# RWKV-7 time mixing plus S5 scan block with gated output projection

A Trainium2 kernel in Tile, and a series of changes to it. Each change is traced through the code, then its result is given.

The kernel streams projection jobs over four 512-token blocks: each `Job` multiplies split hi/lo weights with the normalised input (or, in `stage_a`, the `ya_d` block) held in `hhi` and `hlo`, and yields between groups of matmuls. A unit loop of 24 slots per step runs `scan`, `prep2`, `prep1` and `post2` for 32 (head pair, block) units and advances the job stream `gm` by a credit of `rate` per slot. Evacuations wait in `late` and subtractions in `rest_`; `flush()` and `settle()` issue them around every stream yield made while a job runs. Pools of one to three slots per tag, the `need` conditions and the counters in `DONE` keep the stream from overrunning the units. After the loop, `s5_run` handles the state-space branch together with the remaining `stage_a` jobs, and a final phase mixes both branches into the output.

## The inputs

The reference program's inputs, by name, type and shape:

~~~text
x: float32 [1, 2048, 1024]
norm_g: float32 [1, 1024]
w_in: float32 [1, 1024, 7296]
mu_shift: float32 [1, 3200]
w0: float32 [1, 1024]
w_up: float32 [1, 64, 1024]
a0: float32 [1, 1024]
a_up: float32 [1, 64, 1024]
k_k: float32 [1, 1024]
k_a: float32 [1, 1024]
r_k: float32 [1, 16, 64]
lnx_g: float32 [1, 1024]
lnx_b: float32 [1, 1024]
lam_re: float32 [1, 32, 64]
lam_im: float32 [1, 32, 64]
log_dt: float32 [1, 32]
b_re: float32 [1, 32, 64, 16]
b_im: float32 [1, 32, 64, 16]
c_re: float32 [1, 32, 16, 64]
c_im: float32 [1, 32, 16, 64]
d_skip: float32 [1, 32, 16]
w_glu: float32 [1, 512, 1024]
b_glu: float32 [1, 1024]
p_a: float32 [1, 1024, 1024]
p_b: float32 [1, 512, 1024]
w_out: float32 [1, 1024, 1024]
final_g: float32 [1024]
~~~

## The kernel

This version passes the check below. Parts that the changes do not touch are left out, as marked.

~~~python
import math
from contextlib import ExitStack
import concourse.bass as bass
import concourse.tile as tile
from concourse import mybir
from concourse._compat import with_exitstack
from concourse.masks import make_identity
F32 = mybir.dt.float32
F32R = mybir.dt.float32r
AF = mybir.ActivationFunctionType
ALU = mybir.AluOpType
PSUM = bass.MemoryType.PSUM
DRAM = bass.MemoryType.DRAM
P = 128
T = 2048
D = 1024
NP = 8
TB = 512
NTB = T // TB
C = 64
NC = TB // C
G = 32
GB = 4
SC = 8
NCH = T // SC
EH = math.exp(-0.5)
MAGIC = 12582912.0
RATE = 7.4
SETUP = 2
SKIP = ()
SOLVE = 3
# ... lines 32 to 37 left out
def tile_rwkv7_s5_block(
# ... lines 39 to 41 left out
    norm_g: bass.AP,
    w_in: bass.AP,
    mu_shift: bass.AP,
    w0: bass.AP,
# ... lines 46 to 68 left out
):
# ... lines 70 to 74 left out
    const = ctx.enter_context(tc.tile_pool(name="const", bufs=1))
    wp = ctx.enter_context(tc.tile_pool(name="wp", bufs=2))
    psg = ctx.enter_context(tc.tile_pool(name="psg", bufs=2, space=PSUM))
    psm = ctx.enter_context(tc.tile_pool(name="psm", bufs=3, space=PSUM))
    dram = ctx.enter_context(tc.tile_pool(name="dram", bufs=1, space=DRAM))
    def dtile(name, shape):
        return dram.tile(shape, F32, tag=name, name=name)
# ... lines 82 to 89 left out
    def ctile(name, shape, dt=F32):
        return const.tile(shape, dt, tag=name, name=name)
# ... lines 92 to 94 left out
    ones = wp.tile([P, 4, P], F32, tag="raw", name="ones")[:, 0, :]
# ... lines 96 to 115 left out
    prows = wp.tile([P, 4, P], F32, tag="raw", name="prows")[0:101, 0, :]
# ... lines 117 to 123 left out
    pps = psm.tile([P, 512], F32, tag="m", name="pps")
# ... lines 125 to 136 left out
    def mu(i):
        return prm[:, i:i + 1]
    def omm(i):
        return pd[:, i:i + 1]
    def col(base, i, tl=None):
        tl = prm if tl is None else tl
        return tl[:, base + i:base + i + 1]
    def dma_w(src, nk, name):
        raws = []
        for a in range(0, nk, 4):
            raw = wp.tile([P, 4, P], F32, tag="raw", name=f"raw_{name}_{a}")
            pool.dma_start(out=raw, in_=src[a * P:(a + 4) * P, :].rearrange("(k p) c -> p k c", p=P))
            raws.append(raw)
        return raws
    rest_ = []
    def split_later(hi, lo, src):
        act.copy(hi, src)
        rest_.append(lambda: dve.tensor_tensor(out=lo, in0=src, in1=hi.bitcast(F32), op=ALU.subtract))
    def split_w(raw, name, later=False):
        hi = wp.tile([P, 4, P], F32R, tag="whi", bufs=3, name=f"whi_{name}")
        lo = wp.tile([P, 4, P], F32R, tag="wlo", bufs=3, name=f"wlo_{name}")
        (split_later if later else split)(hi, lo, raw)
        return hi, lo
    def load_w(src, nk, name):
        return [split_w(raw, f"{name}_{i}") for i, raw in enumerate(dma_w(src, nk, name))]
# ... lines 162 to 170 left out
    def gemm(ps, w, xs, nk):
        for _ in gemm_g(ps, w, xs, nk):
            pass
    def split(hi, lo, src, scale=None):
        if scale is None:
            act.copy(hi, src)
            dve.tensor_tensor(out=lo, in0=src, in1=hi.bitcast(F32), op=ALU.subtract)
        else:
            act.activation(out=hi, in_=src, func=AF.Copy, scale=scale)
            dve.scalar_tensor_tensor(out=lo, in0=src, scalar=scale, in1=hi.bitcast(F32), op0=ALU.mult, op1=ALU.subtract)
    phr = ctx.enter_context(ExitStack())
    hp = phr.enter_context(tc.tile_pool(name="hp", bufs=2, side="right"))
    ph1 = ExitStack()
    if True:
        one = ph1.enter_context(tc.tile_pool(name="one", bufs=1))
        up = ph1.enter_context(tc.tile_pool(name="up", bufs=2))
        u1 = ph1.enter_context(tc.tile_pool(name="u1", bufs=1))
        sm = ph1.enter_context(tc.tile_pool(name="sm", bufs=3))
        phz = ph1.enter_context(ExitStack())
        zp = phz.enter_context(tc.tile_pool(name="zp", bufs=3))
        pst = ph1.enter_context(tc.tile_pool(name="pst", bufs=2, space=PSUM))
        pso = ph1.enter_context(tc.tile_pool(name="pso", bufs=1, space=PSUM))
        drx = ph1.enter_context(tc.tile_pool(name="drx", bufs=2, space=DRAM))
        carry = one.tile([P, 25], F32, tag="carry", name="carry")
        pool.memset(carry, 0.0)
        ust = one.tile([P, NP, C], F32, tag="ust", name="ust")
        pool.memset(ust, 0.0)
        HS = (slice(0, 64), slice(64, 128))
        def drain(g):
            for _ in g:
                pass
        selr = one.tile([P, 32], F32, tag="selr", name="selr")
# ... lines 203 to 205 left out
        onec = one.tile([P, 1], F32, tag="onec", name="onec")
        pool.memset(onec, 1.0)
        def c3(t):
            return t.rearrange("p (c t) -> p c t", t=C)
        H, XW, XA, Z, GT, U = {}, {}, {}, {}, {}, {}
        def phase_a(tb, early):
            hhi = hp.tile([P, 8, TB], F32R, tag="hhi", name=f"hhi{tb}")
            hlo = hp.tile([P, 8, TB], F32R, tag="hlo", name=f"hlo{tb}")
            H[tb] = (hhi, hlo)
            def front(j, xs):
                t0 = tb * TB + j * P
                ss = sm.tile([P, 2], F32, tag="ss", name=f"ss_{tb}_{j}")
                for q in range(2):
                    if early:
                        xf = zp.tile([P, TB], F32, tag="rk"[q], name=f"x_{tb}_{j}_{q}")
                    else:
                        xf = u1.tile([P, TB], F32, tag="xh", bufs=2, name=f"x_{tb}_{j}_{q}")
                    sp.dma_start(out=xf, in_=x[t0:t0 + P, 512 * q:512 * q + 512])
                    xs.append(xf)
                yield
                for q in range(2):
                    junk = psm.tile([P, 512], F32, tag="m", name=f"junk_{tb}_{j}_{q}")
                    act.activation(out=junk, in_=xs[q], func=AF.Square, accum_out=ss[:, q:q + 1])
                dve.tensor_tensor(out=ss[:, 0:1], in0=ss[:, 0:1], in1=ss[:, 1:2], op=ALU.add)
                dve.tensor_scalar(out=ss[:, 0:1], in0=ss[:, 0:1], scalar1=1.0 / D, scalar2=1e-6, op0=ALU.mult, op1=ALU.add)
                pool.tensor_tensor(out=ss[:, 0:1], in0=ss[:, 0:1], in1=mhalf, op=ALU.pow)
                yield
                for q in range(2):
                    dve.tensor_scalar(out=xs[q], in0=xs[q], scalar1=ss[:, 0:1], scalar2=None, op0=ALU.mult)
                yield
            def back(j, xs):
                pss = []
                for q in range(2):
                    ps = psm.tile([P, 4, P], F32, tag="m", name=f"tps_{tb}_{j}_{q}")
                    for i in range(4):
                        pe.transpose(ps[:, i, :], xs[q][:, i * P:(i + 1) * P], ident)
                    pss.append(ps)
                    xv = xs[q].rearrange("p (k c) -> p k c", c=P)
                    dve.tensor_tensor(out=xv, in0=ps, in1=prm[:, 93 + 4 * q:97 + 4 * q].unsqueeze(2).to_broadcast([P, 4, P]), op=ALU.mult)
                for q in range(2):
                    split_later(hhi[:, 4 * q:4 * q + 4, j * P:(j + 1) * P], hlo[:, 4 * q:4 * q + 4, j * P:(j + 1) * P], xs[q].rearrange("p (k c) -> p k c", c=P))
            if early:
                nx = []
                drain(front(0, nx))
                yield
                for j in range(TB // P):
                    cur, nx = nx, []
                    if j + 1 < TB // P:
                        drain(front(j + 1, nx))
                    back(j, cur)
                    settle()
                    yield
            else:
                for j in range(TB // P):
                    cur = []
                    yield from front(j, cur)
                    back(j, cur)
                    yield
        def shift(ps, dst, ci):
            act.activation(out=dst, in_=ps, func=AF.Copy, scale=omm(ci))
            def rest():
                dve.scalar_tensor_tensor(out=dst[:, 1:TB], in0=ps[:, 0:TB - 1], scalar=mu(ci), in1=dst[:, 1:TB], op0=ALU.mult, op1=ALU.add)
                dve.scalar_tensor_tensor(out=dst[:, 0:1], in0=carry[:, ci:ci + 1], scalar=mu(ci), in1=dst[:, 0:1], op0=ALU.mult, op1=ALU.add)
                act.copy(carry[:, ci:ci + 1], ps[:, TB - 1:TB])
            rest_.append(rest)
        late = []
        DONE = dict(r=0, v=0)
        units = [(p, tb) for half in range(2) for p in range(NP) for tb in (2 * half, 2 * half + 1)]
        NU = len(units)
        def flush():
            for _ in range(len(late)):
                late.pop(0)()
        def settle():
            for _ in range(len(rest_)):
                rest_.pop(0)()
        class Job:
            def __init__(self, src, tbs, name, fin):
                self.src, self.tbs, self.name, self.fin = src, tbs, name, fin
                self.raws, self.w, self.bg, self.end, self.pre, self.need = None, [], None, None, None, None
            def dma(self):
                if self.raws is None:
                    self.raws = dma_w(self.src, 8, self.name)
            def split(self, i):
                self.dma()
                while len(self.w) <= i:
                    self.w.append(split_w(self.raws[len(self.w)], f"{self.name}_{len(self.w)}", True))
            def run(self):
                pss = [psg.tile([P, TB], F32, tag="g", name=f"p{self.name}_{tb}") for tb in self.tbs]
                if self.pre:
                    self.pre()
                for a in range(2):
                    self.split(a)
                    hi, lo = self.w[a]
                    for i, tb in enumerate(self.tbs):
                        xhi, xlo = H[tb]
                        ps = pss[i]
                        for k in range(4):
                            kk_ = 4 * a + k
                            pe.matmul(ps, hi[:, k, :], xhi[:, kk_, :], start=(kk_ == 0), stop=False)
                            pe.matmul(ps, hi[:, k, :], xlo[:, kk_, :], start=False, stop=False)
                            pe.matmul(ps, lo[:, k, :], xhi[:, kk_, :], start=False, stop=(kk_ == 7))
                            if k == 1:
                                if self.bg:
                                    next(self.bg, None)
                                yield
                        if a == 1:
                            late.append(lambda tb=tb, ps=ps: self.fin(tb, ps))
                        if self.bg:
                            next(self.bg, None)
                        if self.end and a == 1 and tb == self.tbs[-1]:
                            drain(self.end)
                        yield
        def stream(js):
            js = list(js)
            js[0].split(1)
            settle()
            js[1].dma()
            for i, j in enumerate(js):
                nxt = js[i + 1] if i + 1 < len(js) else None
                nx2 = js[i + 2] if i + 2 < len(js) else None
                while j.need and not j.need():
                    yield 1
                ny = 4 * len(j.tbs)
                for y, _ in enumerate(j.run()):
                    if y == ny // 4 and nxt:
                        nxt.split(0)
                    if y == ny - 2:
                        if nxt:
                            nxt.split(1)
                        if nx2:
                            nx2.dma()
                    flush()
                    yield
                    settle()
            flush()
            settle()
            flush()
            settle()
        def with_bg(js, g, gap):
            def spaced():
                for _ in g:
                    for _ in range(gap):
                        yield
            b = spaced()
            for j in js:
                j.bg = b
            js[-1].end = b
            return js
        def lora(tbs):
            def fin(tb, ps):
                zl = u1.tile([P, TB], F32, tag="sq", bufs=2, name=f"zl{tb}")
                shift(ps, zl, 24)
                XW[tb] = hp.tile([P, TB], F32R, tag="xw", name=f"xw{tb}")
                XA[tb] = hp.tile([P, TB], F32R, tag="xa", name=f"xa{tb}")
                def more():
                    act.activation(out=zl[0:64], in_=zl[0:64], func=AF.Tanh)
                    act.copy(XA[tb][64:128], zl[64:128])
                    act.copy(XW[tb][0:64], zl[0:64])
                    def last():
                        dve.tensor_tensor(out=XA[tb][0:64], in0=zl[64:128], in1=XA[tb][64:128].bitcast(F32), op=ALU.subtract)
                        dve.tensor_tensor(out=XW[tb][64:128], in0=zl[0:64], in1=XW[tb][0:64].bitcast(F32), op=ALU.subtract)
                    rest_.append(last)
                late.append(more)
            j = Job(w_in[:, 3072:3200], tbs, f"lora{tbs[0]}", fin)
            j.need = lambda: tbs[0] < 2 or DONE["r"] > 12 + tbs[0]
            return [j]
        def rkv(p, tbs):
            jobs = []
            for i, key in enumerate(("r", "k", "v")):
                def fin(tb, ps, i=i, key=key):
                    dst = zp.tile([P, TB], F32, tag=key, name=f"z{key}{tb}_{p}")
                    shift(ps, dst, i * 8 + p)
                    rest_.append(lambda: Z.__setitem__((p, tb, key), dst))
                j = Job(w_in[:, i * D + p * P:i * D + (p + 1) * P], tbs, f"{key}{p}{tbs[0]}", fin)
                last = units.index((p, tbs[-1]))
                j.need = lambda key=key, last=last: last - 3 < DONE["v" if key == "v" else "r"]
                jobs.append(j)
            return jobs
        base = {"u": 4224, "ga": 3200, "gb": 4736, "ma": 5248, "mb": 6272}
        def extra(kind, i, tbs):
            c0 = base[kind] + i * P
            def fin(tb, ps):
                nm = f"{kind}{i}_{tb}"
                t = u1.tile([P, TB], F32, tag="sq", bufs=2, name="ex" + nm)
                if kind == "gb" or kind == "ga":
                    act.activation(out=t, in_=ps, func=AF.Tanh, scale=0.5)
                    def rest():
                        GA.add((kind, i, tb))
                        dve.scalar_tensor_tensor(out=t, in0=t, scalar=1.0, in1=ps, op0=ALU.add, op1=ALU.mult)
                        pool.dma_start(out=(gb_d if kind == "gb" else ga_d)[tb][i * P:(i + 1) * P, :], in_=t)
                    rest_.append(rest)
                elif kind == "u":
                    tv, pv_ = t.rearrange("p (s c) -> p s c", s=SC), ps.rearrange("p (c s) -> p s c", s=SC)
                    for s in range(SC):
                        act.copy(tv[:, SC - 1 - s, :], pv_[:, s, :])
                    pool.dma_start(out=us_d[i][:, :, tb * 64:(tb + 1) * 64], in_=t.rearrange("p (s c) -> p s c", s=SC))
                else:
                    act.activation(out=t, in_=ps, func=AF.Tanh, scale=0.5)
                    dst = sa_d if kind == "ma" else sb_d
                    pool.dma_start(out=dst[tb][i * P:(i + 1) * P, :], in_=t)
            return Job(w_in[:, c0:c0 + P], tbs, f"{kind}{i}{tbs[0]}", fin)
        SP = {"sg": (u1, "sq", 2), "xh": (u1, "xh", 2)}
        def stile(kind, name):
            pl, tag, n = SP[kind]
            return pl.tile([P, TB], F32, tag=tag, bufs=n, name=name)
        def load_ya(tb):
            hhi = hp.tile([P, 8, TB], F32R, tag="hhi", name=f"yhi{tb}")
            hlo = hp.tile([P, 8, TB], F32R, tag="hlo", name=f"ylo{tb}")
            H[NTB + tb] = (hhi, hlo)
            for k in range(8):
                raw = stile("xh", f"yraw{tb}_{k}")
                sp.dma_start(out=raw, in_=ya_d[tb][k * P:(k + 1) * P, :])
                yield
                split_later(hhi[:, k, :], hlo[:, k, :], raw)
                yield
        def stage_a(m, tbs):
            sgs = {}
            def pre():
                for tb in tbs:
                    sgs[tb] = stile("sg", f"sg{m}_{tb}")
                    sp.dma_start(out=sgs[tb], in_=sa_d[tb][m * P:(m + 1) * P, :])
            def fin(key, ps):
                tb = key - NTB
                dve.scalar_tensor_tensor(out=sgs[tb], in0=sgs[tb], scalar=1.0, in1=ps, op0=ALU.add, op1=ALU.mult)
                sp.dma_start(out=pa_d[tb][m * P:(m + 1) * P, :], in_=sgs[tb])
            j = Job(p_a[:, m * P:(m + 1) * P], tuple(NTB + tb for tb in tbs), f"pa{m}_{tbs[0]}", fin)
            j.pre = pre
            j.need = lambda: DONE["r"] == NU
            return j
        LW = {}
        GA = set()
        def lora_dma(p):
            lraw = wp.tile([P, 2, P], F32, tag="lraw", bufs=1, name=f"lraw_{p}_{len(LW)}")
            for i, src in enumerate((w_up, a_up)):
                for j in range(2):
                    sp.dma_start(out=lraw[64 * j:64 * j + 64, i, :], in_=src[0, :, p * P:(p + 1) * P])
            return lraw
        def lora_w(p, half, lraw):
            n = f"_{p}_{half}"
            lhi = wp.tile([P, 2, P], F32R, tag="lhi", bufs=1, name="lhi" + n)
            llo = wp.tile([P, P], F32R, tag="llo", bufs=1, name="llo" + n)
# ... lines 447 to 450 left out
        def prep1(p, tb):
# ... lines 452 to 456 left out
            psi = psm.tile([P, TB], F32, tag="m", name="psi" + n)
            pe.matmul(psi, lhi[:, 1, :], xa, start=True, stop=False)
            pe.matmul(psi, llo[64:128, :], xa[64:128, :], start=False, stop=True)
            th = u1.tile([P, TB], F32, tag="tha", name="tha" + n)
            act.activation(out=th, in_=psi, func=AF.Tanh, bias=col(33, p, pd), scale=0.5)
            psw = psm.tile([P, TB], F32, tag="m", name="psw" + n)
            pe.matmul(psw, lhi[:, 0, :], xw, start=True, stop=False)
            pe.matmul(psw, llo[0:64, :], xw[0:64, :], start=False, stop=True)
            g = u1.tile([P, TB], F32, tag="G", name="G" + n)
# ... lines 466 to 468 left out
            sq = u1.tile([P, TB], F32, tag="sq", bufs=2, name="sq" + n)
            act.activation(out=sq, in_=k, func=AF.Square, scale=col(41, p))
            yield
            kh = u1.tile([P, TB], F32, tag="kh", name="kh" + n)
# ... lines 473 to 476 left out
            eg = u1.tile([P, TB], F32, tag="eG", name="eG" + n)
# ... lines 478 to 481 left out
            pss = psm.tile([P, TB], F32, tag="m", name="pss" + n)
# ... lines 483 to 486 left out
            dd = sm.tile([P, NC], F32, tag="dd", name="dd" + n)
# ... lines 488 to 490 left out
            bk = u1.tile([P, NC, 3, C], F32, tag="BK", name="BK" + n)
# ... lines 492 to 497 left out
            dec = sm.tile([P, NC, 1], F32, tag="dec", name="dec" + n)
            dve.tensor_copy(dec, c3(eg)[:, :, C - 1:C])
            ar = up.tile([P, NC, 2 * C], F32, tag="AR", bufs=3, name="AR" + n)
# ... lines 501 to 507 left out
        def post1(p, tb):
            n = f"_{p}_{tb}"
            u = U[p, tb]
            po = u["po"]
            y = u1.tile([P, TB], F32, tag="y", name="y" + n)
            act.copy(y, po)
            u["y"] = y
        def post1b(p, tb):
            n = f"_{p}_{tb}"
            u = U[p, tb]
            sq = u1.tile([P, TB], F32, tag="ysq", name="ysq" + n)
            act.activation(out=sq, in_=u["y"], func=AF.Square)
            u["ysq"] = sq
            gt = GT[p, tb] = u1.tile([P, TB], F32, tag="gt", name="gt" + n)
            sp.dma_start(out=gt, in_=ga_d[tb][p * P:(p + 1) * P, :])
        def bcast2(dst, src):
            for h in range(2):
                sp.dma_start(out=dst[HS[h]], in_=src[h].partition_broadcast(64))
        def sums(a, b, i):
            ps = psm.tile([P, TB], F32, tag="m", name=f"sums{i}")
# ... lines 528 to 531 left out
            rows = u1.tile([P, TB], F32, tag="ysq", name=f"rows{i}")
            yield
            sd = drx.tile([4, TB], F32, tag="sd", name=f"sd{i}")
            sd2 = drx.tile([2, TB], F32, tag="sd2", name=f"sd2{i}")
# ... lines 536 to 541 left out
            if b:
                cmp_ = sm.tile([P, 8], F32, tag="cmp", name=f"cmp{i}")
                sp.dma_start(out=cmp_, in_=sd[0:2].rearrange("r (a b) -> (r a) b", b=8))
            if a:
                rkb = U[a]["rkb"] = up.tile([P, TB], F32, tag="rkv", bufs=3, name=f"rkb{i}")
                bcast2(rkb, sd[2:4])
            yield
            if b:
# ... lines 550 to 552 left out
                rs = U[b]["rs"] = u1.tile([P, TB], F32, tag="ysq", name=f"rs{i}")
# ... lines 554 to 572 left out
        def prep2(p, tb):
# ... lines 574 to 576 left out
            at = up.tile([P, NC, 2, 2 * C], F32, tag="AT", name="AT" + n)
            ld = drx.tile([2, 2, NC, 32, 32], F32, tag="ld", name="ld" + n)
            for c2 in range(NC // 4):
                pas = [psm.tile([P, 4, 2 * C], F32, tag="m", name=f"A{n}_{c2}_{h}") for h in range(2)]
# ... lines 581 to 598 left out
            ix = u1.tile([P, 32, 32], F32, tag="IX", name="IX" + n)
# ... lines 600 to 602 left out
            bt = up.tile([P, NC, 2, C], F32, tag="BT", name="BT" + n)
            for h in range(2):
                pb = psm.tile([P, NC, C], F32, tag="m", name=f"pb{n}_{h}")
# ... lines 606 to 609 left out
            su = up.tile([P, NC, P], F32, tag="SU", name="SU" + n)
            u.update(su=su, at=at, bt=bt)
            pv = psm.tile([P, NC, C], F32, tag="m", name="pv" + n)
# ... lines 613 to 620 left out
            rf = u1.tile([P, 8, 32], F32, tag="RF", name="RF" + n)
            tm = u1.tile([P, 8, 32], F32, tag="TM", name="TM" + n)
# ... lines 623 to 634 left out
            rd = drx.tile([2, 2, NC, 8, 4, 32], F32, tag="rd", name="rd" + n)
# ... lines 636 to 638 left out
            r64 = up.tile([P, NC, C], F32, tag="R64", name="R64" + n)
# ... lines 640 to 648 left out
            t11 = u1.tile([P, NC, 32], F32, tag="TM", name="T11" + n)
            zt = u1.tile([P, NC, 32], F32, tag="RF", name="ZT" + n)
# ... lines 651 to 653 left out
            pz = psm.tile([P, TB], F32, tag="m", name="pz" + n)
# ... lines 655 to 664 left out
            pr = psm.tile([P, TB], F32, tag="m", name="pr" + n)
# ... lines 666 to 673 left out
        def scan(p, tb):
# ... lines 675 to 677 left out
            po = u["po"] = pso.tile([P, TB], F32, tag="o", name="po" + n)
            for c in range(NC):
                dec = decs[:, c, :]
                cur = su[:, c, :]
                px = pst.tile([P, 512], F32, tag="st", name=f"px{n}_{c}")
                for h in range(2):
                    pe.matmul(px[HS[h], 0:C], at[:, c, h, 0:C], cur[:, HS[h]], start=True, stop=True)
                rh = sm.tile([P, C], F32, tag="rh", name=f"rh{n}_{c}")
                dve.tensor_copy(rh, px[:, 0:C])
                us = sm.tile([P, C], F32, tag="us", name=f"us{n}_{c}")
# ... lines 688 to 693 left out
                pu = pst.tile([P, 512], F32, tag="st", name=f"pu{n}_{c}")
# ... lines 695 to 699 left out
                pn = pst.tile([P, 512], F32, tag="st", name=f"pn{n}_{c}")
# ... lines 701 to 713 left out
        MU, AD, SU = ALU.mult, ALU.add, ALU.subtract
        S5 = {}
        def tt(o_, a, b, op):
            dve.tensor_tensor(out=o_, in0=a, in1=b, op=op)
        def ts(o_, a, s1, op0, s2=None, op1=None):
            if op1 is None:
                dve.tensor_scalar(out=o_, in0=a, scalar1=s1, scalar2=None, op0=op0)
            else:
                dve.tensor_scalar(out=o_, in0=a, scalar1=s1, scalar2=s2, op0=op0, op1=op1)
        def s5_setup(s5):
            def st(name, shape=None):
                return s5.tile(shape or [P, G], F32, tag=name, name=name)
            lam = u1.tile([G, 2, 2, C], F32, tag="kh", name="lamrows")
# ... lines 727 to 731 left out
            x1 = u1.tile([P, G, 16], F32, tag="tha", name="x1")
            x2 = u1.tile([P, G, 16], F32, tag="G", name="x2")
            tb3 = u1.tile([P, G, 16], F32, tag="eG", name="tb3")
# ... lines 735 to 737 left out
            for i, s in enumerate((c_re, c_im)):
                cr = u1.tile([P, 4, C], F32, tag=("gt", "ysq")[i], name=f"cl{i}") if False else s5.tile([P, 4, C], F32, tag=f"cl{i}", name=f"cl{i}")
# ... lines 740 to 743 left out
            kd = S5["kd"] = dram.tile([G, 16, 15, 16], F32, tag="kd", name="kd")
# ... lines 745 to 756 left out
            for i, t_ in enumerate((lr, li)):
                ps = psm.tile([P, 512], F32, tag="m", name=f"lamps{i}")
# ... lines 759 to 762 left out
            ki = s5.tile([P, G], mybir.dt.int32, tag="ki", name="ki")
# ... lines 764 to 825 left out
            HG = G // 2
# ... lines 827 to 886 left out
            for i, cr in enumerate(crs):
                for a in range(4):
                    ps = psm.tile([P, 512], F32, tag="m", name=f"cps{i}_{a}")
# ... lines 890 to 892 left out
                    if i == 0:
                        act.copy(cst1[0:64, gs, :], src)
                        act.activation(out=cst2[64:128, gs, :], in_=src, func=AF.Copy, scale=-1.0)
                    else:
                        act.activation(out=cst1[64:128, gs, :], in_=src, func=AF.Copy, scale=-1.0)
                        act.activation(out=cst2[0:64, gs, :], in_=src, func=AF.Copy, scale=-1.0)
                    yield
            ts(x2[0:64], x2[0:64], -1.0, MU)
            bst1 = S5["bst1"] = st("bst1", [P, G, 16])
            bst2 = S5["bst2"] = st("bst2", [P, G, 16])
            def bc(f):
                return f.unsqueeze(2).to_broadcast([P, G, 16])
            tt(bst1, x1, bc(fr), MU)
            tt(tb3, x2, bc(fi), MU)
# ... lines 907 to 912 left out
            yield
            dsel = S5["dsel"] = st("dsel", [P, G, 16])
            tt(dsel, hsel.unsqueeze(1).to_broadcast([P, G, 16]), bc(dcol), MU)
            yield
        def s5_run():
            ph2 = ExitStack()
            sb = ph2.enter_context(tc.tile_pool(name="s5b", bufs=2))
            s1 = ph2.enter_context(tc.tile_pool(name="s5c", bufs=1))
            psy = ph2.enter_context(tc.tile_pool(name="psy", bufs=3, space=PSUM))
            SP["sg"] = (sb, "sg", 3)
            SP["xh"] = (sb, "xh", 2)
            kd, plr, pli, rho, e9, p4 = (S5[k] for k in ("kd", "plr", "pli", "rho", "e9", "p4"))
            cst1, cst2, bst1, bst2, dsel = (S5[k] for k in ("cst1", "cst2", "bst1", "bst2", "dsel"))
            NB = G // GB
            CE, CW, TB_ = {}, {}, {}
            def tables_e(B):
                cw = s1.tile([P, 2, GB, NCH + 1], F32, tag="cw", name=f"cw{B}")
                gs = slice(GB * B, GB * B + GB)
                for i in range(2):
                    act.copy(cw[:, i, :, 0:9], e9[:, :, i, gs].rearrange("p m g -> p g m"))
                yield
                m, q = 8, 0
                while m < NCH:
                    lo, nw = cw[:, :, :, 1:m + 1], cw[:, :, :, m + 1:2 * m + 1]
                    shp = [P, 2, GB, m]
                    er = p4[:, q, 0:1, gs].unsqueeze(3).to_broadcast(shp)
                    ei = p4[:, q, 1:2, gs].unsqueeze(3).to_broadcast(shp)
                    tmp = s1.tile([P, 2, GB, NCH // 2], F32, tag="cwt", name=f"cwt{B}_{m}")
                    tt(tmp[:, :, :, 0:m], lo, ei, MU)
                    yield
                    tt(nw, lo, er, MU)
                    yield
                    tt(nw[:, 0], nw[:, 0], tmp[:, 1, :, 0:m], SU)
                    yield
                    tt(nw[:, 1], nw[:, 1], tmp[:, 0, :, 0:m], AD)
                    yield
                    m, q = 2 * m, q + 1
                CW[B] = cw
                yield
            def spread(b):
                ce = CE[b] = sb.tile([P, 2, GB, NCH + 1], F32, tag="ce", name=f"ce{b}")
                for j in range(2):
                    sp.dma_start(out=ce[HS[j]], in_=CW[b // 2][HS[b % 2]])
            def tables_m(b):
                gs = slice(GB * b, GB * b + GB)
                n = f"_{b}"
                shp = [P, GB, 16, SC]
                def pw(t_, lo_):
                    return t_[:, lo_:lo_ + SC, gs].rearrange("p s g -> p g s").unsqueeze(2).to_broadcast(shp)
                def cf(t_):
                    return t_[:, gs, :].unsqueeze(3).to_broadcast(shp)
                def comb(dst, lo_, c_a, c_b):
                    tmp = s1.tile(shp, F32, tag="tmp", name=f"tmp{n}_{lo_}")
                    tt(dst, pw(plr, lo_), cf(c_a), MU)
                    yield
                    tt(tmp, pw(pli, lo_), cf(c_b), MU)
                    yield
                    tt(dst, dst, tmp, AD)
                    yield
                ur_ = sb.tile([P, GB, NCH], F32, tag="uR", name="uR" + n)
                r0 = 64 * (b % 2)
                sp.dma_start(out=ur_, in_=us_d[b // 2][r0:r0 + 64].rearrange("(g h) s c -> (h s) g c", h=16))
                i1 = s1.tile(shp, F32, tag="i1", name="i1" + n)
                yield from comb(i1, 0, bst1, bst2)
                kps = psm.tile([P, GB, 16], F32, tag="m", name="kps" + n)
                for g in range(GB):
                    pe.matmul(kps[:, g, :], i1[:, g].rearrange("p h s -> p (h s)"), cst1[:, GB * b + g, :], start=True, stop=True)
                ps = psm.tile([P, GB, P], F32, tag="m", name="mps" + n)
                for g in range(GB):
                    pe.transpose(ps[:, g, :], i1[:, g].rearrange("p h s -> p (h s)"), ident)
                yield
                m1 = sb.tile([P, GB, P], F32, tag="m1", name="m1" + n)
                m2 = sb.tile([P, GB, P], F32, tag="m2", name="m2" + n)
                act.copy(m1, ps)
                act.copy(m2[:, :, 0:64], ps[:, :, 64:128])
                act.activation(out=m2[:, :, 64:128], in_=ps[:, :, 0:64], func=AF.Copy, scale=-1.0)
                ks = s1.tile([P, GB, 16], F32, tag="ks", name="ks" + n)
                tt(ks, kps, dsel[:, gs, :], AD)
                for g in range(GB):
                    sp.dma_start(out=kd[GB * b + g, :, 7:15, :].rearrange("h s k -> h s k"), in_=ks[:, g, :])
                yield
                tg = s1.tile([P, GB, P], F32, tag="tg", name="tg" + n)
                for s in range(SC):
                    sp.dma_start(
                        out=tg.rearrange("(h s) g x -> s h g x", s=SC)[s],
                        in_=kd[gs, :, s:s + SC, :].rearrange("g h t k -> h g (t k)"))
                o1 = sb.tile(shp, F32, tag="o1", name="o1" + n)
                o2 = sb.tile(shp, F32, tag="o2", name="o2" + n)
                yield from comb(o1, 1, cst1, cst2)
                act.copy(o2[0:64], o1[64:128])
                act.activation(out=o2[64:128], in_=o1[0:64], func=AF.Copy, scale=-1.0)
                yield
                yield
                tk = sb.tile(shp, F32, tag="tk", name="tk" + n)
                act.copy(tk.rearrange("p g k t -> p g t k"), tg.rearrange("p g (t k) -> p g t k", k=16))
                TB_[b] = (ur_, m1, m2, o1, o2, tk)
                yield
            PX, PX2, PY = {}, {}, {}
            def head(j):
                b, g = divmod(j, GB)
                ur_, m1, m2 = TB_[b][:3]
                px = PX[j] = psm.tile([P, 2, NCH], F32, tag="m", name=f"px{j}")
                pe.matmul(px[:, 0, :], m1[:, g, :], ur_[:, g, :], start=True, stop=True)
                pe.matmul(px[:, 1, :], m2[:, g, :], ur_[:, g, :], start=True, stop=True)
            def middle(j):
# ... lines 1018 to 1021 left out
                xa_ = sb.tile([P, NCH], F32, tag="xa", name=f"xa{j}")
                xb_ = sb.tile([P, NCH], F32, tag="xb", name=f"xb{j}")
# ... lines 1024 to 1028 left out
                pp = sb.tile([P, NCH + 1], F32, tag="pp", name=f"pp{j}")
# ... lines 1030 to 1033 left out
                ya_ = sb.tile([P, NCH], F32, tag="ya", name=f"ya{j}")
                yb_ = sb.tile([P, NCH], F32, tag="yb", name=f"yb{j}")
# ... lines 1036 to 1039 left out
            YO = {}
            def tail(j):
                b, g = divmod(j, GB)
                ur_, _, _, o1, o2, tk = TB_[b]
                if j % 2 == 0:
                    PY[j // 2] = psy.tile([P, 2, NCH], F32, tag="y", name=f"py{j}")
# ... lines 1046 to 1048 left out
                pe.matmul(py, o1[:, g].rearrange("p k t -> p (k t)"), ya_, start=False, stop=False)
                pe.matmul(py, o2[:, g].rearrange("p k t -> p (k t)"), yb_, start=False, stop=True)
            def gelu(j):
                b, g = divmod(2 * j, GB)
                y = PY.pop(j)
                q = sb.tile([P, 2, NCH], F32, tag="q", name=f"q{j}")
# ... lines 1055 to 1061 left out
                if g == 0:
                    YO[b] = s1.tile([P, GB, NCH], F32, tag="yo", name=f"yo{b}")
# ... lines 1064 to 1069 left out
            gm = stream(with_bg([stage_a(m, (2,)) for m in range(2)], load_ya(3), 1) + [stage_a(m, (3,)) for m in range(2)]
                        + [stage_a(m, (2, 3)) for m in range(2, 8)])
            ly = load_ya(2)
            te = tables_e(0)
            tm = tables_m(0)
            for _ in range(60):
                next(te, None)
                next(tm, None)
                next(ly, None)
                settle()
            drain(te)
            spread(0)
            drain(tm)
            drain(ly)
            settle()
            head(0)
            gel = []
            credit, rate = 0.0, 84.0 / (G * 5)
            te = tm = none
            for j in range(G + 3):
                b, g = divmod(j, GB)
                if g == 0 and b + 1 < NB:
                    drain(tm)
                    tm = tables_m(b + 1)
                    if b % 2 == 0:
                        spread(b + 1)
                        if b + 2 < NB:
                            te = tables_e(b // 2 + 1)
                if g == 2 and b % 2 and b + 1 < NB:
                    drain(te)
                    spread(b + 1)
                mid = middle(j) if j < G else none
                for step in range(5):
                    next(mid, None)
                    if step == 0 and j + 1 < G:
                        if (j + 1) % GB == 0:
                            drain(tm)
                        head(j + 1)
                    if step == 2 and 1 <= j <= G:
# ... lines 1109 to 1121 left out
            for q in gel:
                drain(q)
            drain(gm)
            ph2.close()
        units = [(p, tb) for half in range(2) for p in range(NP) for tb in (2 * half, 2 * half + 1)]
        NU = len(units)
# ... lines 1128 to 1130 left out
        rest = rest[1:]
        for q, m in zip(range(4, 8), (2, 3, 2, 3)):
            exs += [("ga", q)] + rest[:m]
            rest = rest[m:]
        exs += rest
        h0, h1 = (0, 1), (2, 3)
        jobs = []
        it = iter(exs)
        def take(n, tbs):
            return [extra(*next(it), tbs) for _ in range(n)]
        pro = lora(h0) + rkv(0, h0)
        pro2 = take(6, h0) + rkv(1, h0)
        for q, ne in zip(range(2, 8), (3, 4, 4, 4, 3, 2)):
            jobs += take(ne, h0) + rkv(q, h0)
        xs = list(it)
        jobs += [extra(*e, (0,)) for e in xs]
        jobs += with_bg([extra(*e, (1,)) for e in xs], phase_a(2, False), 1)
        jobs += with_bg(lora((2,)) + rkv(0, (2,)), phase_a(3, False), 1) + lora((3,)) + rkv(0, (3,))
        it = iter(exs)
        for q, ne in zip(range(1, 8), (2, 4, 3, 4, 3, 4, 3)):
            jobs += take(ne, h1) + rkv(q, h1)
        xs = list(it)
        ns = 3
        jobs += [extra(*e, h1) for e in xs[:-ns]]
        jobs += [extra(*e, (2,)) for e in xs[-ns:]]
        jobs += with_bg([extra(*e, (3,)) for e in xs[-ns:]], load_ya(0), 1)
        jobs += with_bg([stage_a(m, (0,)) for m in range(4)], load_ya(1), 1)
        jobs += [stage_a(m, (1,)) for m in range(4)] + [stage_a(m, (0, 1)) for m in range(4, 8)]
        with tc.manual_schedule():
            for tb in h0:
                drain(phase_a(tb, True))
            drain(stream(pro))
            gm = stream(pro2 + jobs)
            lora_w(0, 0, lora_dma(0))
            for _ in prep1(*units[0]):
                next(gm)
                next(gm)
            credit = 0.0
            rate = RATE * 4 / 24
            none = iter(())
            for n in range(-1, NU + 1):
                sc = scan(*units[n]) if 0 <= n < NU else none
                p2 = prep2(*units[n + 1]) if n + 1 < NU else none
                a = units[n + 2] if n + 2 < NU else None
                b = units[n - 1] if 1 <= n else None
                a2 = units[n + 1] if n + 1 < NU else None
                p1, sg = none, none
                q2 = post2(*b) if b else none
                if n == NU - 1:
                    phz.close()
                    s5 = phr.enter_context(tc.tile_pool(name="s5", bufs=1, side="right"))
                    setup = s5_setup(s5)
                for slot in range(24):
# ... lines 1184 to 1202 left out
                    if slot == P1 and a:
                        while (*a, "v") not in Z:
                            next(gm)
                        p1 = prep1(*a)
                    next(p1, None)
                    if slot >= P2:
                        next(q2, None)
                    if n >= NU - 1:
                        for _ in range(SETUP):
                            next(setup, None)
                    credit += rate
                    while credit >= 1:
                        if next(gm, None):
                            break
                        credit -= 1
                drain(sc)
                drain(p2)
                drain(p1)
                drain(q2)
            drain(setup)
            drain(gm)
            ph1.close()
            s5_run()
    phr.close()
    with ExitStack() as ph3:
        wo = ph3.enter_context(tc.tile_pool(name="wo", bufs=1))
        e2 = ph3.enter_context(tc.tile_pool(name="e2", bufs=2))
        e1 = ph3.enter_context(tc.tile_pool(name="e1", bufs=1))
        pso = ph3.enter_context(tc.tile_pool(name="psout", bufs=1, space=PSUM))
        fgb = wo.tile([P, D], F32, tag="fgb", name="fgb")
        sp.dma_start(out=fgb, in_=final_g.partition_broadcast(P))
        whi = wo.tile([P, 8, D], F32R, tag="wohi", name="wohi")
        wlo = wo.tile([P, 8, D], F32R, tag="wolo", name="wolo")
        for k in range(8):
            raw = e2.tile([P, 8, P], F32, tag="xres", name=f"woraw{k}")
# ... lines 1238 to 1240 left out
        for tb in range(NTB):
            hi = e1.tile([P, 4, TB], F32R, tag="yshi", name=f"yshi{tb}")
            lo = e1.tile([P, 4, TB], F32R, tag="yslo", name=f"yslo{tb}")
            for k in range(4):
                raw = e2.tile([P, TB], F32, tag="sgb", name=f"ysraw{tb}_{k}")
                sp.dma_start(out=raw.rearrange("p (s c) -> p s c", s=SC), in_=ys_d[k][:, :, tb * 64:(tb + 1) * 64])
                split(hi[:, k, :].rearrange("p (c s) -> p c s", s=SC), lo[:, k, :].rearrange("p (c s) -> p c s", s=SC), raw.rearrange("p (s c) -> p c s", s=SC), scale=0.5)
            gb = e1.tile([P, 4, TB], F32, tag="gbl", name=f"gbl{tb}")
            sp.dma_start(out=gb, in_=gb_d[tb].rearrange("(k p) t -> p k t", p=P))
            bhi = e1.tile([P, 4, TB], F32R, tag="ybhi", name=f"ybhi{tb}")
            blo = e1.tile([P, 4, TB], F32R, tag="yblo", name=f"yblo{tb}")
            for m in range(4):
                w = load_w(w_glu[:, 512 + m * P:512 + (m + 1) * P], 4, f"glu2{m}_{tb}")
                ps = psg.tile([P, TB], F32, tag="g", name=f"pg2{m}_{tb}")
                gemm(ps, w, (hi, lo), 4)
                th = e2.tile([P, TB], F32, tag="gth", name=f"g2th{m}_{tb}")
# ... lines 1257 to 1259 left out
                ps = psg.tile([P, TB], F32, tag="g", name=f"pg1{m}_{tb}")
# ... lines 1261 to 1263 left out
            mhi = e1.tile([P, 8, TB], F32R, tag="mhi", name=f"mhi{tb}")
            mlo = e1.tile([P, 8, TB], F32R, tag="mlo", name=f"mlo{tb}")
            for m in range(8):
                w = load_w(p_b[:, m * P:(m + 1) * P], 4, f"pb{m}_{tb}")
                ps = psg.tile([P, TB], F32, tag="g", name=f"ppb{m}_{tb}")
                gemm(ps, w, (bhi, blo), 4)
                sg = e2.tile([P, TB], F32, tag="sgb", name=f"sgb{m}_{tb}")
                sp.dma_start(out=sg, in_=sb_d[tb][m * P:(m + 1) * P, :])
                pa = e2.tile([P, TB], F32, tag="pal", name=f"pal{m}_{tb}")
# ... lines 1273 to 1276 left out
            for j in range(TB // P):
                t0 = tb * TB + j * P
                js = slice(j * P, (j + 1) * P)
                xt = e2.tile([P, D], F32, tag="xres", name=f"xres{tb}_{j}")
                sp.dma_start(out=xt, in_=x[t0:t0 + P, :])
                for q in range(2):
                    ps = pso.tile([P, TB], F32, tag=f"out{q}", name=f"pout{tb}_{j}_{q}")
# ... lines 1284 to 1289 left out
                sq = e2.tile([P, D], F32, tag="osq", name=f"osq{tb}_{j}")
                ss = e2.tile([P, 1], F32, tag="oss", name=f"oss{tb}_{j}")
# ... lines 1292 to 1296 left out
_INS = ['x', 'norm_g', 'w_in', 'mu_shift', 'w0', 'w_up', 'a0', 'a_up', 'k_k', 'k_a', 'r_k', 'lnx_g', 'lnx_b',
        'lam_re', 'lam_im', 'log_dt', 'b_re', 'b_im', 'c_re', 'c_im', 'd_skip', 'w_glu', 'b_glu', 'p_a', 'p_b',
        'w_out', 'final_g']
_OUTS = [((1, 2048, 1024), 'float32')]
def kernel(**inputs):
# ... lines 1302 to 1308 left out
    for name in _INS:
        a = _np.ascontiguousarray(inputs[name])
        arrays[f"in_{name}_dram"] = a
        args.append(nc.dram_tensor(f"in_{name}_dram", a.shape, _mybir.dt.from_np(a.dtype), kind="ExternalInput").ap())
    for i, (shape, dtype) in enumerate(_OUTS):
        dt = _mybir.dt.from_np(_np.dtype(dtype))
        args.append(nc.dram_tensor(f"out_{i}_dram", shape, dt, kind="ExternalOutput").ap())
# ... lines 1316 to 1321 left out
~~~

## The check

Each version is built for the chip and then run in the instruction-level simulator with its race detector on. The run must end, and the outputs must be finite and agree with the reference within bounds. A version can fail by a data race (a PSUM bank conflict among them), a semaphore race, a deadlock, NaN or inf, wrong values, a read of memory that it has not written, or a refusal by the build. The simulator fills memory that was never written with NaN and refuses most reads of bytes that still belong to an earlier tile. Tile gives a tile its slot at its first write; tiles of one tag take their slots in the order in which the code first writes them, while other ready work may be reordered; a deadlock over slots is found when the kernel is built.

## Change 1, to the kernel above

~~~diff
--- before.py
+++ after.py
@@ -378,7 +378,7 @@
                     rest_.append(lambda: Z.__setitem__((p, tb, key), dst))
                 j = Job(w_in[:, i * D + p * P:i * D + (p + 1) * P], tbs, f"{key}{p}{tbs[0]}", fin)
                 last = units.index((p, tbs[-1]))
-                j.need = lambda key=key, last=last: last - 3 < DONE["v" if key == "v" else "r"]
+                j.need = lambda key=key, last=last: last - (4 if key == "v" else 3) < DONE["v" if key == "v" else "r"]
                 jobs.append(j)
             return jobs
         base = {"u": 4224, "ga": 3200, "gb": 4736, "ma": 5248, "mb": 6272}
~~~

The change lets a `v` job start one unit earlier against `DONE["v"]`, and leaves the `zp` pool and its `v` tag as they were. Two things are to be checked: whether a free `v` slot can always be had when `shift` first writes `dst`, and whether the last readers of the earlier `v` tile never queue behind an instruction that waits for that slot.

For `rkv(7, h0)` the `v` job has `last` = 15. The new condition, 11 < `DONE["v"]`, opens at 12, when unit 12 still owes its `v` reads. The job writes the tiles of units 14 and 15, so those of 12, 13, 14 and 15 overlap in the three slots of `zp`. The stream does arrive early: 24 slots give 29.6 yields, 59.2 per pair of units, against 8·`ne` + 24 = 40 to 56 per pair; 368 yields precede this job, which puts it in n = 11 or before, while unit 12 is only in `prep2` at n = 11.

The fourth tile is first written by `act.activation(out=dst, ...)` in `shift`, which waits for unit 12. The next `settle()` puts the `scalar_tensor_tensor` over the same `dst` on VectorE, which stops too. `tc.manual_schedule()` keeps these two queues in the written order, and the Trainium skill's PSUM page bars GpSimd and DMA from PSUM, so no PSUM tile is emptied any more. The matmuls leading to unit 12's reads cannot run, and weight copies behind the activation keep both `raw` slots held. The circle is closed.

Verdict: it deadlocks.

Result: the version deadlocked.

~~~text
DeadlockException: Deadlock detected!
Tile zv1_7_9771 (needed by I-9772, InstActivation from kernel.py::265) is waiting for a slot of tag 'v' of pool 'zp' (bufs=3); all of that tag's slots are held by zv0_6_8682, zv0_7_9746, zv1_6_8734.
Tile raw_mb40_0_9828 (needed by I-9829, InstDMACopy from kernel.py::148) is waiting for a slot of tag 'raw' of pool 'wp' (bufs=2); all of that tag's slots are held by raw_mb30_0_9760, raw_mb30_4_9762.
If the tiles on a line above must be live at the same time, raise bufs= for their tag or give some of them another tag.
  line 1316, in kernel: with _tile.TileContext(nc) as tc:
~~~

## Change 2, to the kernel above

~~~diff
--- before.py
+++ after.py
@@ -430,7 +430,6 @@
                 sp.dma_start(out=pa_d[tb][m * P:(m + 1) * P, :], in_=sgs[tb])
             j = Job(p_a[:, m * P:(m + 1) * P], tuple(NTB + tb for tb in tbs), f"pa{m}_{tbs[0]}", fin)
             j.pre = pre
-            j.need = lambda: DONE["r"] == NU
             return j
         LW = {}
         GA = set()
~~~

The change removes the `need` condition from the `stage_a` jobs, so the stream may start them before `DONE["r"]` reaches `NU`. Two things are to be checked: whether `sg` tiles held from `pre` to `fin` under tag `sq` can share its two slots with `prep1`'s `sq` without a circular wait, and whether every `ya_d` block is written before `load_ya` reads it.

`pre` takes its `sg` tiles through `SP["sg"]`, which is `(u1, "sq", 2)`, before the job's first matmul. A job over `(0, 1)` therefore holds both slots of `sq` until `fin` of the first block, which `flush()` issues after the sixth of eight yields. Before those jobs lie 512 yields of extras, 368 of `lora` and `rkv`, and 32 of single-block `stage_a`: 912. At 29.6 per pass, n = 29 ends at 917.6, plus the advances made before the loop. So two-block jobs are under way in that pass, in which `prep1` of unit (7, 3) is issued.

There `act.activation(out=sq, in_=k, func=AF.Square, ...)` finds no slot. `tc.manual_schedule()` keeps ScalarE in the written order, so it stops. VectorE work in `prep1` and `scan` that must wait for ScalarE's later instructions then stands ahead of `fin`, whose output DMA alone frees `sg`. Each side waits for the other.

The `ya_d` blocks are not the fault: `load_ya(0)` and `load_ya(1)` read units 0 to 15, and they follow `rkv(7, h1)`, which needs 28 < `DONE["r"]`.

Verdict: it deadlocks.

Result: the version deadlocked.

~~~text
DeadlockException: Deadlock detected!
Tile sq_7_3_24344 (needed by I-24345, InstActivation from kernel.py::469) is waiting for a slot of tag 'sq' of pool 'u1' (bufs=2); all of that tag's slots are held by sg6_0_24281, sg6_1_24283.
If the tiles on a line above must be live at the same time, raise bufs= for their tag or give some of them another tag.
  line 1315, in kernel: with _tile.TileContext(nc) as tc:
~~~

## Change 3, to the kernel above

~~~diff
--- before.py
+++ after.py
@@ -269,6 +269,7 @@
                 act.copy(carry[:, ci:ci + 1], ps[:, TB - 1:TB])
             rest_.append(rest)
         late = []
+        YA, YL = set(), set()
         DONE = dict(r=0, v=0)
         units = [(p, tb) for half in range(2) for p in range(NP) for tb in (2 * half, 2 * half + 1)]
         NU = len(units)
@@ -313,18 +314,25 @@
                         if self.bg:
                             next(self.bg, None)
                         if self.end and a == 1 and tb == self.tbs[-1]:
-                            drain(self.end)
+                            for _ in self.end:
+                                settle()
                         yield
         def stream(js):
             js = list(js)
             js[0].split(1)
             settle()
             js[1].dma()
+            lastbg = None
             for i, j in enumerate(js):
                 nxt = js[i + 1] if i + 1 < len(js) else None
                 nx2 = js[i + 2] if i + 2 < len(js) else None
                 while j.need and not j.need():
+                    flush()
+                    settle()
+                    if lastbg:
+                        next(lastbg, None)
                     yield 1
+                lastbg = j.bg
                 ny = 4 * len(j.tbs)
                 for y, _ in enumerate(j.run()):
                     if y == ny // 4 and nxt:
@@ -341,7 +349,7 @@
             settle()
             flush()
             settle()
-        def with_bg(js, g, gap):
+        def with_bg(js, g, gap, end=True):
             def spaced():
                 for _ in g:
                     for _ in range(gap):
~~~

The change settles between steps of the final background drain, makes the `need` wait flush, settle and advance `lastbg`, and adds unused `YA`, `YL` and an unused `end` parameter. Two things are to be checked: whether a `phase_a` or `load_ya` step taken during a wait finds its `hhi`, `hlo` and `xh` slots releasable, and whether callbacks run by the added `settle()` calls keep the order their data needs.

All jobs of one `with_bg` group share a generator, and the group's last job runs it out over `self.end`. So `lastbg` is live only when a later member of a group waits. Members of the `stage_a` group share one condition, met by their first. In the `phase_a(3, False)` group, `r` and `k` need 13 < `DONE["r"]` after `lora((2,))` has required more than 14; only `v` can wait. By then three jobs have made 12 advances: four steps each for j = 0, 1, 2. Step 13 writes the two `xh` tiles of j = 3, and `settle()` has issued the subtractions of j = 2. `hhi3` was first written at step 4, after the `(1,)` extras that read `hhi1`. Later steps write no new `xh` tile, so every slot is releasable.

`split_later` issues `act.copy` before it queues the subtraction, and `rest_` is popped from the front. The `more` of `lora` runs in a `flush()` after the `settle()` that issued the `rest` of its `shift`. The `v` job reads `H[2]`; `H[3]` is first read by `lora((3,))`, after the settled loop over `self.end`.

Verdict: it passes the check.

Result: the version passed the check.

## Change 4, to the kernel above

~~~diff
--- before.py
+++ after.py
@@ -313,7 +313,8 @@
                         if self.bg:
                             next(self.bg, None)
                         if self.end and a == 1 and tb == self.tbs[-1]:
-                            drain(self.end)
+                            for _ in self.end:
+                                settle()
                         yield
         def stream(js):
             js = list(js)
@@ -1080,7 +1081,6 @@
             drain(te)
             spread(0)
             drain(tm)
-            drain(ly)
             settle()
             head(0)
             gel = []
@@ -1147,7 +1147,7 @@
         jobs += with_bg([extra(*e, (1,)) for e in xs], phase_a(2, False), 1)
         jobs += with_bg(lora((2,)) + rkv(0, (2,)), phase_a(3, False), 1) + lora((3,)) + rkv(0, (3,))
         it = iter(exs)
-        for q, ne in zip(range(1, 8), (2, 4, 3, 4, 3, 4, 3)):
+        for q, ne in zip(range(1, 8), (3, 4, 4, 4, 4, 4, 4)):
             jobs += take(ne, h1) + rkv(q, h1)
         xs = list(it)
         ns = 3
~~~

The change settles between steps of the final background drain, removes `drain(ly)` from `s5_run`, and moves more `h1` extra jobs ahead of the `rkv` jobs. Two things are to be checked: whether `load_ya(2)` has fully filled its `hhi` and `hlo` before `stage_a` reads them, and whether the `Z` tiles still arrive for `prep1` without the stream stalling on an unmet `need`.

`load_ya(2)` yields twice for each of eight `k`, 16 times in all. The opening loop of `s5_run` makes 60 passes, each with `next(ly, None)` and then `settle()`. The last `split_later` comes in pass 16, its subtraction is issued by that pass's `settle()`, and pass 17 ends the generator. `gm` is only created before this loop; no `next(gm)` stands ahead of `head(0)`. Both halves of `H[NTB + 2]` are issued before `stage_a` reads them.

The cumulative extras ahead of `rkv(1)` to `rkv(7)` in `h1` become 3, 7, 11, 15, 19, 23, 27 instead of 2, 6, 9, 13, 16, 20, 23. Extras carry no `need`, and `while (*a, "v") not in Z:` pulls `gm` through them. The `rkv` conditions read only `DONE` and are unchanged; the kernel above leaves that same loop at the same slot, so they are met there. Thirty-two extras leave five, enough for `xs[-ns:]` with `ns` of 3.

In the loop over `self.end`, `settle()` issues each subtraction after the `act.copy` that `split_later` already issued.

Verdict: it passes the check.

Result: the version passed the check.

## Change 5, to the kernel above

~~~diff
--- before.py
+++ after.py
@@ -366,9 +366,7 @@
                         dve.tensor_tensor(out=XW[tb][64:128], in0=zl[0:64], in1=XW[tb][0:64].bitcast(F32), op=ALU.subtract)
                     rest_.append(last)
                 late.append(more)
-            j = Job(w_in[:, 3072:3200], tbs, f"lora{tbs[0]}", fin)
-            j.need = lambda: tbs[0] < 2 or DONE["r"] > 12 + tbs[0]
-            return [j]
+            return [Job(w_in[:, 3072:3200], tbs, f"lora{tbs[0]}", fin)]
         def rkv(p, tbs):
             jobs = []
             for i, key in enumerate(("r", "k", "v")):
~~~

The change removes the `need` condition from the `lora` job, so the second-half `lora` jobs no longer wait for `DONE["r"]`. Two things are to be checked: whether all `prep1` readers of the earlier `xw` and `xa` tiles can run before the new tiles take their slots in `hp`, and whether `zl` and `prep1`'s `sq` can share tag `sq` without a circular wait.

`hp` gives tag `xa` two slots, so `XA[3]` takes the slot of `XA[1]`, which `prep1` reads for every unit of block 1, last for (7, 1), unit 15, issued at n = 13. The last condition still standing before `lora((3,))` is that of `v` for (0, 2): `last` = 16, so 13 < `DONE["v"]`, which opens two units short. With 440 yields ahead of it at 29.6 per pass, less the advances before the loop, the job is reached in n = 13 or before.

Its `more` issues `act.copy(XA[tb][64:128], zl[64:128])`, the first write of `XA[3]`, ahead of unit 15's matmuls on `xa`. ScalarE waits there, and `last` stops VectorE on the same tile. TensorE keeps the written order too, and matmuls of `scan` that stand ahead of `psi` and `psw` of `prep1` wait for operands that these two engines would have to write, so the matmuls that would release `XA[1]` never run. Weight copies behind the stopped copy also keep both `raw` slots held.

The `sq` tag does not decide: the two `lora` jobs are separate, one `zl` each, and the other slot is left for `prep1`.

Verdict: it deadlocks.

Result: the version deadlocked.

~~~text
DeadlockException: Deadlock detected!
Tile raw_v03_0_11930 (needed by I-11931, InstDMACopy from kernel.py::148) is waiting for a slot of tag 'raw' of pool 'wp' (bufs=2); all of that tag's slots are held by raw_k03_0_11789, raw_k03_4_11791.
Tile xa3_11803 (needed by I-11843, InstTensorCopy from kernel.py::362) is waiting for a slot of tag 'xa' of pool 'hp' (bufs=2); all of that tag's slots are held by xa1_525, xa2_11268.
If the tiles on a line above must be live at the same time, raise bufs= for their tag or give some of them another tag.
  line 1314, in kernel: with _tile.TileContext(nc) as tc:
~~~
